# Pacing of the first layer's RMSNorm work for the later prompt tiles inside the input projection

A Trainium2 kernel in raw Bass for eight cores, reviewed for correctness before it was run.

## The reference

~~~python
import jax, jax.numpy as jnp
from jax import lax
import numpy as np
D_MODEL = 1024
BATCH = 8
SEQ = 2048
DEPTH = 2
DEC_BATCH = 128
DEC_SEQ = 8
PAST_LEN = 16384
PAGE_SIZE = 128
MIX_WIDTH = D_MODEL
POOL_WIDTH = MIX_WIDTH // 2
CONV_WIDTH = MIX_WIDTH - POOL_WIDTH
POOL_WINDOWS = (2, 4, 8, 16)
N_POOL_GROUPS = len(POOL_WINDOWS)
POOL_GC = POOL_WIDTH // N_POOL_GROUPS
POOL_BUF = max(POOL_WINDOWS) - 1
CONV_K = 3
CONV_BUF = CONV_K - 1
N_CONV_HEADS = 8
D_FF = 4 * D_MODEL
PLE_DIM = 256
IN_COLS = POOL_WIDTH + 3 * CONV_WIDTH
EPS = 1e-6
kernel_name = "hybrid_pool_shortconv_decoder_step"
def rmsnorm(x, g):
    xf = x.astype(jnp.float32)
    y = xf * lax.rsqrt(jnp.mean(xf * xf, axis=-1, keepdims=True) + EPS)
    return (y * g.astype(jnp.float32)).astype(x.dtype)
def pool_mixer(u, buf, start, pool_w, pool_scale):
    T = u.shape[1]
    ext = jnp.concatenate([buf, u], axis=1)
    extf = ext.astype(jnp.float32)
    cs = jnp.concatenate([jnp.zeros_like(extf[:, :1]), jnp.cumsum(extf, axis=1)], axis=1)
    pos = start + jnp.arange(T)
    L = POOL_BUF
    outs = []
    for g, w in enumerate(POOL_WINDOWS):
        sl = slice(g * POOL_GC, (g + 1) * POOL_GC)
        win_sum = cs[:, L + 1:L + 1 + T, sl] - cs[:, L + 1 - w:L + 1 - w + T, sl]
        cnt = jnp.minimum(w, pos + 1).astype(jnp.float32)
        d = win_sum / cnt[None, :, None] - extf[:, L:, sl]
        outs.append(jnp.einsum('btc,cd->btd', d.astype(u.dtype), pool_w[g]))
    out = jnp.concatenate(outs, axis=-1) * pool_scale
    return out, ext[:, -L:]
def short_conv(v, buf, w, b):
    T = v.shape[1]
    ext = jnp.concatenate([buf, v], axis=1)
    z = b + sum(w[k] * ext[:, k:k + T] for k in range(CONV_K))
    return z, ext[:, -CONV_BUF:]
def trunk(x, p, pool_bufs, conv_bufs, start,
          norm_mix, w_in, pool_w, pool_scale, conv_w, conv_b, w_out,
          norm_mlp, w_up, w_down, norm_ple, w_ple_gate, w_ple_proj, norm_f):
    h = x
    new_pool, new_conv = [], []
    for i in range(DEPTH):
        a = rmsnorm(h, norm_mix[i])
        proj = jnp.einsum('btd,de->bte', a, w_in[i])
        u = proj[..., :POOL_WIDTH]
        bg = proj[..., POOL_WIDTH:POOL_WIDTH + CONV_WIDTH]
        cg = proj[..., POOL_WIDTH + CONV_WIDTH:POOL_WIDTH + 2 * CONV_WIDTH]
        v = proj[..., POOL_WIDTH + 2 * CONV_WIDTH:]
        y_pool, pb = pool_mixer(u, pool_bufs[i], start, pool_w[i], pool_scale[i])
        z, cb = short_conv(cg * v, conv_bufs[i], conv_w[i], conv_b[i])
        y_conv = bg * z
        mix = jnp.concatenate([y_pool, y_conv], axis=-1)
        h = h + jnp.einsum('btm,md->btd', mix, w_out[i])
        m = rmsnorm(h, norm_mlp[i])
        f = jax.nn.relu(jnp.einsum('btd,df->btf', m, w_up[i]))
        h = h + jnp.einsum('btf,fd->btd', f * f, w_down[i])
        gate = jax.nn.sigmoid(jnp.einsum('btd,de->bte', rmsnorm(h, norm_ple[i]), w_ple_gate[i]))
        h = h + gate * jnp.einsum('btq,qd->btd', p[i], w_ple_proj[i])
        new_pool.append(pb)
        new_conv.append(cb)
    return rmsnorm(h, norm_f), jnp.stack(new_pool), jnp.stack(new_conv)
def setup_inputs(seed: int = 0) -> dict:
    key = jax.random.key(seed)
    ks = jax.random.split(key, 24)
    n = lambda k, s, sc=1.0: jax.random.normal(k, s, jnp.float32) * sc
    return {
        "x_prompt": n(ks[0], (BATCH, SEQ, D_MODEL)),
        "x_sample": n(ks[1], (DEC_BATCH, DEC_SEQ, D_MODEL)),
        "state_pool": n(ks[2], (DEPTH, DEC_BATCH, POOL_BUF, POOL_WIDTH)),
        "state_conv": n(ks[3], (DEPTH, DEC_BATCH, CONV_BUF, CONV_WIDTH)),
        "p_prompt": n(ks[4], (DEPTH, BATCH, SEQ, PLE_DIM)),
        "p_sample": n(ks[5], (DEPTH, DEC_BATCH, DEC_SEQ, PLE_DIM)),
        "norm_mix": 1.0 + n(ks[6], (DEPTH, D_MODEL), 0.05),
        "w_in": n(ks[7], (DEPTH, D_MODEL, IN_COLS), D_MODEL ** -0.5),
        "pool_w": n(ks[8], (DEPTH, N_POOL_GROUPS, POOL_GC, POOL_GC), POOL_GC ** -0.5),
        "pool_scale": 1.0 + n(ks[9], (DEPTH, POOL_WIDTH), 0.1),
        "conv_w": n(ks[10], (DEPTH, CONV_K, CONV_WIDTH), CONV_K ** -0.5),
        "conv_b": n(ks[11], (DEPTH, CONV_WIDTH), 0.02),
        "w_out": n(ks[12], (DEPTH, MIX_WIDTH, D_MODEL), MIX_WIDTH ** -0.5),
        "norm_mlp": 1.0 + n(ks[13], (DEPTH, D_MODEL), 0.05),
        "w_up": n(ks[14], (DEPTH, D_MODEL, D_FF), D_MODEL ** -0.5),
        "w_down": n(ks[15], (DEPTH, D_FF, D_MODEL), D_FF ** -0.5),
        "norm_ple": 1.0 + n(ks[16], (DEPTH, D_MODEL), 0.05),
        "w_ple_gate": n(ks[17], (DEPTH, D_MODEL, D_MODEL), D_MODEL ** -0.5),
        "w_ple_proj": n(ks[18], (DEPTH, PLE_DIM, D_MODEL), PLE_DIM ** -0.5),
        "norm_f": 1.0 + n(ks[19], (D_MODEL,), 0.05),
    }
def reference(x_prompt, x_sample, state_pool, state_conv, p_prompt, p_sample,
              norm_mix, w_in, pool_w, pool_scale, conv_w, conv_b, w_out,
              norm_mlp, w_up, w_down, norm_ple, w_ple_gate, w_ple_proj, norm_f):
    weights = (norm_mix, w_in, pool_w, pool_scale, conv_w, conv_b, w_out,
               norm_mlp, w_up, w_down, norm_ple, w_ple_gate, w_ple_proj, norm_f)
    pool0 = jnp.zeros((DEPTH, x_prompt.shape[0], POOL_BUF, POOL_WIDTH), x_prompt.dtype)
    conv0 = jnp.zeros((DEPTH, x_prompt.shape[0], CONV_BUF, CONV_WIDTH), x_prompt.dtype)
    y_prompt, new_pool_prompt, new_conv_prompt = trunk(x_prompt, p_prompt, pool0, conv0, 0, *weights)
    y_sample, new_pool_sample, new_conv_sample = trunk(x_sample, p_sample, state_pool, state_conv, PAST_LEN, *weights)
    return (y_prompt, y_sample, new_pool_prompt, new_conv_prompt, new_pool_sample, new_conv_sample)
~~~

## The kernel before

This version gave wrong values:

~~~text
output 0 (8, 2048, 1024): relative error 7.750e-02 (under 2e-2 is asked for); farthest at (6, 473, 87): 1.0732061862945557 for -0.7099538445472717
output 1 (128, 8, 1024): relative error 5.103e-03 (under 2e-2 is asked for); farthest at (9, 3, 292): -0.08538516610860825 for -0.05844835937023163
output 2 (2, 8, 15, 512): relative error 2.481e-02 (under 2e-2 is asked for); farthest at (0, 1, 8, 47): 3.215911388397217 for 3.423356294631958
output 3 (2, 8, 2, 512): relative error 3.907e-02 (under 2e-2 is asked for); farthest at (0, 3, 1, 123): 10.579270362854004 for 9.645669937133789
output 4 (2, 128, 15, 512): relative error 2.645e-03 (under 2e-2 is asked for); farthest at (1, 112, 13, 284): 1.9951586723327637 for 1.9732463359832764
output 5 (2, 128, 2, 512): relative error 5.190e-03 (under 2e-2 is asked for); farthest at (1, 61, 0, 187): -6.173047065734863 for -6.245102882385254
~~~

~~~python
import numpy as np
from contextlib import ExitStack
import concourse.bass as bass
import concourse.mybir as mybir
from concourse.bass_utils import run_bass_kernel_spmd
F32 = mybir.dt.float32
BF16 = mybir.dt.bfloat16
AF = mybir.ActivationFunctionType
ALU = mybir.AluOpType
NCORES = 8
D = 1024
KT = 8
SEQ = 2048
NS = 128
NSEQ = 16
DSEQ = 8
DEPTH = 2
DFF = 4096
PLE = 256
EPS = 1e-6
POOL_BUF = 15
CONV_BUF = 2
ER = POOL_BUF + DSEQ
CR = CONV_BUF + DSEQ
TW = [512, 512, 512, 512, 128]
TOFF = [0, 512, 1024, 1536, 2048]
NTOK = SEQ + NS
NT = 5
SMP = 4
NSLOT = 9
V_NMIX, V_NMLP, V_NPLE, V_NF, V_PSC, V_CW, V_CB = 0, 16, 32, 48, 56, 64, 88
NVEC = 96
class Ch:
    def __init__(self, name):
        self.name = name
        self.count = 0
        self.sem = None
class Buf:
    __slots__ = ("w", "r", "arena")
    def __init__(self, arena=False):
        self.w = {}
        self.r = {}
        self.arena = arena
def _merge(dst, src):
    for c, v in src.items():
        if dst.get(c, 0) < v:
            dst[c] = v
class Prog:
    ENGS = ["pe", "act", "dve", "pool", "sp"]
    def __init__(self):
        self.engs = {n: Ch(n) for n in self.ENGS}
        self.progs = {n: [] for n in self.ENGS}
        self.waited = {n: {} for n in self.ENGS}
        self.chans = []
        self.barrier = {}
        self.arena_bufs = []
    def chan(self, name):
        c = Ch(name)
        self.chans.append(c)
        return c
    def abuf(self):
        b = Buf(arena=True)
        self.arena_bufs.append(b)
        return b
    def stage_barrier(self):
        for b in self.arena_bufs:
            _merge(self.barrier, b.w)
            _merge(self.barrier, b.r)
    def op(self, eng, fn, reads=(), writes=(), signal=True, chan=None):
        need = {}
        for b in reads:
            _merge(need, b.w)
        for b in writes:
            _merge(need, b.w)
            _merge(need, b.r)
            if b.arena:
                _merge(need, self.barrier)
        waits = []
        wd = self.waited[eng]
        pe_ch = self.engs["pe"]
        for c, v in need.items():
            if eng == "pe" and c is pe_ch:
                continue
            if wd.get(c, 0) < v:
                waits.append((c, v))
                wd[c] = v
        if chan is not None:
            chan.count += 16
            tok = {chan: chan.count}
            sig = (chan, 16)
        else:
            ch = self.engs[eng]
            tok = {ch: ch.count + 1}
            if signal:
                ch.count += 1
                sig = (ch, 1)
            else:
                sig = None
        self.progs[eng].append((waits, fn, sig))
        for b in reads:
            _merge(b.r, tok)
        for b in writes:
            b.w = dict(tok)
            b.r = {}
        return tok
class Agenda:
    def __init__(self):
        self.now = 0.0
        self.items = []
        self.n = 0
    def after(self, ahead, fn):
        self.n += 1
        self.items.append((self.now + ahead, self.n, fn))
    def advance(self, by):
        self.now += by
        while True:
            due = [it for it in self.items if it[0] <= self.now]
            if not due:
                return
            it = min(due, key=lambda z: (z[0], z[1]))
            self.items.remove(it)
            it[2]()
    def drain(self):
        while self.items:
            it = min(self.items, key=lambda z: (z[0], z[1]))
            self.items.remove(it)
            self.now = max(self.now, it[0])
            it[2]()
def build():
    nc = bass.Bass("TRN2", target_bir_lowering=False)
    dt_in = lambda name, shape: nc.dram_tensor(name, shape, F32, kind="ExternalInput").ap()
    dt_out = lambda name, shape: nc.dram_tensor(name, shape, F32, kind="ExternalOutput").ap()
    x_p = dt_in("x_p", [4, 128, KT, 512])
    x_s = dt_in("x_s", [128, KT, NS])
    sp_in = dt_in("sp_in", [DEPTH, 128, 4, NSEQ * POOL_BUF])
    sc_in = dt_in("sc_in", [128, DEPTH, 4, NSEQ * CONV_BUF])
    p_in = dt_in("p_in", [DEPTH, 128, 2, NTOK])
    vecs = dt_in("vecs", [128, NVEC])
    w_in = dt_in("w_in", [DEPTH, 8, 128, KT, 256])
    pool_w = dt_in("pool_w", [DEPTH, 128, 4, 128])
    w_out = dt_in("w_out", [DEPTH, 4, 128, KT, 256])
    w_up = dt_in("w_up", [DEPTH, 16, 128, KT, 256])
    w_down = dt_in("w_down", [DEPTH, 16, 128, KT, 256])
    w_gate = dt_in("w_gate", [DEPTH, 4, 128, KT, 256])
    w_ple = dt_in("w_ple", [DEPTH, 128, 2, D])
    y_p = dt_out("y_p", [4, 128, KT, 512])
    y_s = dt_out("y_s", [128, KT, NS])
    npp = dt_out("npp", [DEPTH, 128, 4, POOL_BUF])
    ncp = dt_out("ncp", [DEPTH, 128, 4, CONV_BUF])
    nps = dt_out("nps", [DEPTH, 128, 4, NSEQ * POOL_BUF])
    ncs = dt_out("ncs", [DEPTH, 128, 4, NSEQ * CONV_BUF])
    P = Prog()
    A = Agenda()
    es = ExitStack()
    with es:
        sb = lambda name, shape, dt: es.enter_context(nc.sbuf_tensor(name, shape, dt))
        h = [sb(f"h{t}", [128, KT, TW[t]], F32) for t in range(NT)]
        xn = [sb(f"xn{t}", [128, KT, TW[t]], BF16) for t in range(NT)]
        fm_all = sb("fm", [128, KT * NTOK], BF16)
        fm = [fm_all[:, KT * TOFF[t]:KT * (TOFF[t] + TW[t])].rearrange("p (k n) -> p k n", k=KT) for t in range(NT)]
        ring = sb("ring", [128, NSLOT, KT * 256], BF16)
        pE = sb("pE", [128, 2176], F32)
        pT = pE[:].bitcast(BF16).rearrange("p (k n) -> p k n", k=2)
        sq = sb("sq", [128, 4, 512], BF16)
        rstd = sb("rstd", [128, 2, 512], F32)
        EH = sb("EH", [128, 4, NSEQ * POOL_BUF], F32)
        CVH = sb("CVH", [128, DEPTH, 4, NSEQ * CONV_BUF], F32)
        carryE = sb("carryE", [128, 4, POOL_BUF], F32)
        carryCV = sb("carryCV", [128, 4, CONV_BUF], F32)
        vec = sb("vec", [128, NVEC], F32)
        ones = sb("ones", [128, 128], BF16)
        invcnt = sb("invcnt", [128, 16], F32)
        pwb = sb("pwb", [128, 4, 128], BF16)
        sqs = sb("sqs", [128, KT, NS], BF16)
        arena = sb("arena", [128, 2600], F32)
        psum = [es.enter_context(nc.psum_tensor(f"ps{i}", [128, 512], F32)) for i in range(8)]
        af = lambda off, n: arena[:, off:off + n]
        E_T = [pE[:, i * 528:(i + 1) * 528] for i in range(4)]
        T_T = [af(0, 528), af(528, 528)]
        CV_T = [af(1056, 516), af(1572, 516)]
        Z_T = af(2088, 512)
        R_T = [af(0, 512), af(512, 512), af(1024, 512), af(1536, 512)]
        G_T = [af(0, 512), af(512, 512)]
        TMP_T = [af(1024, 512), af(1536, 512)]
        yt = [fm_all[:, i * 8192:(i + 1) * 8192].bitcast(F32).rearrange("p (k n) -> p k n", k=KT) for i in range(2)]
        hB = [[Buf() for _ in range(NT)] for _ in range(KT)]
        xnB = [[Buf() for _ in range(NT)] for _ in range(KT)]
        fmB = [[Buf() for _ in range(NT)] for _ in range(KT)]
        psB = [Buf() for _ in range(8)]
        slotB = [Buf() for _ in range(NSLOT)]
        sqB = [Buf() for _ in range(4)]
        sqsB = [Buf() for _ in range(KT)]
        rstdB = [Buf(), Buf()]
        EHB, vecB, onesB, invB, pwbB = [Buf() for _ in range(4)], Buf(), Buf(), Buf(), Buf()
        CVHB = [[Buf() for _ in range(4)] for _ in range(DEPTH)]
        carryEB = [Buf() for _ in range(4)]
        carryCVB = [Buf() for _ in range(4)]
        EB = [P.abuf() for _ in range(4)]
        EhB = [P.abuf() for _ in range(4)]
        TB = [P.abuf() for _ in range(2)]
        CVB = [P.abuf() for _ in range(2)]
        CVhB = [P.abuf() for _ in range(2)]
        ZB = P.abuf()
        RB = [P.abuf() for _ in range(4)]
        GB = [P.abuf() for _ in range(2)]
        TMPB = [P.abuf() for _ in range(2)]
        pTB = P.abuf()
        ytB = [[Buf() for _ in range(KT)] for _ in range(2)]
        st = dict(bank=0, sq=0, norm=0, r=0, g=0, e=0, cv=0)
        reserved = set()
        def rot(key, n):
            i = st[key]
            st[key] = (i + 1) % n
            return i
        def next_bank():
            while True:
                b = rot("bank", 8)
                if b not in reserved:
                    return b
        ring_ch = [P.chan(f"ring{i}") for i in range(NSLOT)]
        x_ch = [P.chan(f"x{i}") for i in range(2 * NT)]
        misc_ch = [P.chan(f"mi{i}") for i in range(3)]
        eh_ch, pw_ch, p_ch = P.chan("eh"), P.chan("pw"), P.chan("p")
        st_ch = [P.chan(f"st{i}") for i in range(4)]
        y_ch = [P.chan(f"y{i}") for i in range(4)]
        def vcol(c):
            return vec[:, c:c + 1]
        wq = []
        for l in range(DEPTH):
            for half in range(2):
                wq += [w_in[l, part * 2 + half] for part in (0, 2, 3, 1)]
            wq += [w_out[l, i] for i in range(4)]
            for q in range(4):
                wq += [w_up[l, q * 4 + i] for i in range(4)] + [w_down[l, q * 4 + i] for i in range(4)]
            wq += [w_gate[l, i] for i in range(4)] + [w_ple[l]]
        ws = dict(issued=0, taken=0, free=[True] * NSLOT, slot={})
        def ws_pump():
            while ws["issued"] < len(wq) and any(ws["free"]):
                i = ws["issued"]
                s_ = ws["free"].index(True)
                ws["slot"][i] = s_
                src = wq[i].rearrange("p a b -> p (a b)")
                gate = [hB[7][min(3, (i - 2) // 2)]] if 4 <= i < NSLOT else []
                P.op("pool", lambda e, s_=s_, src=src: e.dma_start(out=ring[:, s_, :], in_=src),
                     reads=gate, writes=[slotB[s_]], chan=ring_ch[s_])
                ws["free"][s_] = False
                ws["issued"] += 1
        def ws_take():
            i = ws["taken"]
            ws["taken"] += 1
            assert i < ws["issued"], "weight block not yet issued"
            return ws["slot"][i]
        def ws_free(s_):
            ws["free"][s_] = True
            ws_pump()
        def wcol(s_, cc, k):
            o = k * 256 + cc * 128
            return ring[:, s_, o:o + 128]
        def mm(b, o, w, lhs, lB, rhs, rB, start, stop):
            P.op("pe", lambda e: e.matmul(psum[b][:, o:o + w], lhsT=lhs, rhs=rhs, start=start, stop=stop),
                 reads=lB + rB, writes=[psB[b]], signal=stop)
        def proj(s_, cc, act, actB, t):
            b = next_bank()
            for k in range(KT):
                mm(b, 0, TW[t], wcol(s_, cc, k), [slotB[s_]], act[t][:, k, :], [actB[k][t]], k == 0, k == KT - 1)
            return b
        def step(t, n=KT):
            A.advance(n * (TW[t] / 2400.0 + 0.0025))
        def load_x(t):
            src = x_s if t == SMP else x_p[t]
            for hf in range(2):
                ks = slice(hf * 4, hf * 4 + 4)
                P.op("sp", lambda e, src=src, t=t, ks=ks: e.dma_start(out=h[t][:, ks, :], in_=src[:, ks, :]),
                     writes=[hB[k][t] for k in range(hf * 4, hf * 4 + 4)], chan=x_ch[2 * t + hf])
        P.op("pool", lambda e: e.memset(ones[:], 1.0), writes=[onesB])
        P.op("sp", lambda e: e.dma_start(out=vec[:], in_=vecs), writes=[vecB], chan=misc_ch[0])
        load_x(SMP)
        load_x(0)
        P.op("sp", lambda e: e.dma_start(out=EH[:], in_=sp_in[0]), writes=EHB, chan=eh_ch)
        P.op("sp", lambda e: e.dma_start(out=CVH[:], in_=sc_in), writes=CVHB[0] + CVHB[1], chan=misc_ch[1])
        for t in range(1, 4):
            load_x(t)
        ws_pump()
        for i in range(16):
            P.op("pool", lambda e, i=i: e.memset(invcnt[:, i:i + 1], 1.0 / (i + 1)), writes=[invB])
        class Norm:
            def __init__(self, t, gbase, dst, dstB, extra=()):
                self.t, self.gbase, self.dst, self.dstB, self.extra = t, gbase, dst, dstB, list(extra)
                self.tw = TW[t]
                self.b = None
                self.done = 0
            def square(self, k):
                t, tw = self.t, self.tw
                if t == SMP:
                    q = (sqs[:, k, :], sqsB[k])
                else:
                    i = rot("sq", 4)
                    q = (sq[:, i, :], sqB[i])
                P.op("act", lambda e: e.activation(out=q[0], in_=h[t][:, k, :], func=AF.Square),
                     reads=[hB[k][t]], writes=[q[1]])
                return q
            def stat(self, q):
                tw = self.tw
                if self.b is None:
                    self.b = next_bank()
                    reserved.add(self.b)
                b, first, last = self.b, self.done == 0, self.done == KT - 1
                self.done += 1
                P.op("pe", lambda e: e.matmul(psum[b][:, 0:tw], lhsT=ones[:], rhs=q[0], start=first, stop=last),
                     reads=[q[1], onesB], writes=[psB[b]])
                A.now += tw / 2400.0 + 0.0025
                if last:
                    self.finish()
            def finish(self):
                b, tw = self.b, self.tw
                n_ = rot("norm", 2)
                self.n = n_
                P.op("act", lambda e: e.activation(out=rstd[:, n_, 0:tw], in_=psum[b][:, 0:tw], func=AF.Ln, scale=1.0 / D, bias=EPS),
                     reads=[psB[b]], writes=[rstdB[n_]])
                P.op("act", lambda e: e.activation(out=rstd[:, n_, 0:tw], in_=rstd[:, n_, 0:tw], func=AF.Exp, scale=-0.5),
                     reads=[rstdB[n_]], writes=[rstdB[n_]])
                reserved.discard(b)
            def apply(self, k):
                t, tw, n_ = self.t, self.tw, self.n
                P.op("dve", lambda e: e.scalar_tensor_tensor(out=self.dst[:, k, 0:tw], in0=h[t][:, k, :], scalar=vcol(self.gbase + k),
                                                             in1=rstd[:, n_, 0:tw], op0=ALU.mult, op1=ALU.mult),
                     reads=[hB[k][t], rstdB[n_], vecB], writes=[self.dstB[k]] + self.extra)
            def whole(self):
                for k in range(KT):
                    self.stat(self.square(k))
                for k in range(KT):
                    self.apply(k)
            def follow(self, k, lag=2.2, then=None):
                q = self.square(k)
                def later():
                    self.stat(q)
                    if self.done == KT:
                        def spread(i):
                            def f_():
                                self.apply(i)
                                self.apply(i + 1)
                                if i + 2 == KT and then is not None:
                                    then()
                            return f_
                        for i in range(0, KT, 2):
                            A.after(0.6 + i * 0.45, spread(i))
                A.after(lag, later)
        def to_xn(t, gbase):
            return Norm(t, gbase, xn[t], [xnB[k][t] for k in range(KT)])
        def u_unit(l, s_, g, t):
            smp = t == SMP
            tw = TW[t]
            i = rot("e", 4)
            E = E_T[i]
            if smp:
                ev = E[:, 0:NSEQ * ER].rearrange("p (s r) -> p s r", r=ER)
                P.op("pool", lambda e: e.tensor_copy(out=ev[:, :, 0:POOL_BUF], in_=EH[:, g, :].rearrange("p (s r) -> p s r", r=POOL_BUF)),
                     reads=[EHB[g]], writes=[EhB[i]])
            elif t == 0:
                P.op("pool", lambda e: e.memset(E[:, 0:POOL_BUF], 0.0), writes=[EhB[i]])
            else:
                P.op("pool", lambda e: e.tensor_copy(out=E[:, 0:POOL_BUF], in_=carryE[:, g, :]),
                     reads=[carryEB[g]], writes=[EhB[i]])
            b = proj(s_, g % 2, xn, xnB, t)
            if smp:
                tok = lambda T: T[:, 0:NSEQ * ER].rearrange("p (s r) -> p s r", r=ER)[:, :, POOL_BUF:ER]
                P.op("act", lambda e: e.activation(out=tok(E), in_=psum[b][:, 0:tw].rearrange("p (s r) -> p s r", r=DSEQ), func=AF.Copy),
                     reads=[psB[b]], writes=[EB[i]])
                P.op("pool", lambda e: e.tensor_copy(out=EH[:, g, :].rearrange("p (s r) -> p s r", r=POOL_BUF), in_=ev[:, :, DSEQ:ER]),
                     reads=[EB[i], EhB[i]], writes=[EHB[g]])
                n = NSEQ * ER
                out = fm[t][:, g, :].rearrange("p (s r) -> p s r", r=DSEQ)
            else:
                tok = lambda T: T[:, POOL_BUF:POOL_BUF + tw]
                P.op("act", lambda e: e.activation(out=tok(E), in_=psum[b][:, 0:tw], func=AF.Copy),
                     reads=[psB[b]], writes=[EB[i]])
                P.op("pool", lambda e: e.tensor_copy(out=carryE[:, g, :], in_=E[:, tw:tw + POOL_BUF]),
                     reads=[EB[i]], writes=[carryEB[g]])
                n = POOL_BUF + tw
                out = fm[t][:, g, :]
            step(t)
            src, srcB = E, [EB[i], EhB[i]]
            for L in range(1, g + 2):
                sh = 1 << (L - 1)
                v = (1 << L) - 1
                ti = (L - 1) % 2
                P.op("dve", lambda e, T=T_T[ti], src=src, v=v, sh=sh: e.tensor_tensor(
                    out=T[:, v:n], in0=src[:, v:n], in1=src[:, v - sh:n - sh], op=ALU.add),
                    reads=srcB, writes=[TB[ti]])
                src, srcB = T_T[ti], [TB[ti]]
            w_ = 2 << g
            P.op("dve", lambda e: e.scalar_tensor_tensor(out=out, in0=tok(src), scalar=1.0 / w_, in1=tok(E), op0=ALU.mult, op1=ALU.subtract),
                 reads=srcB + [EB[i]], writes=[fmB[g][t]])
            if t == 0:
                nfix = w_ - 1
                P.op("dve", lambda e: e.tensor_tensor(out=src[:, POOL_BUF:POOL_BUF + nfix], in0=src[:, POOL_BUF:POOL_BUF + nfix], in1=invcnt[:, 0:nfix], op=ALU.mult),
                     reads=srcB + [invB], writes=srcB)
                P.op("dve", lambda e: e.tensor_tensor(out=out[:, 0:nfix], in0=src[:, POOL_BUF:POOL_BUF + nfix], in1=E[:, POOL_BUF:POOL_BUF + nfix], op=ALU.subtract),
                     reads=srcB + [EB[i]], writes=[fmB[g][t]])
        def conv_units(l, sc, sv, sbb, j, t):
            smp = t == SMP
            tw = TW[t]
            i = rot("cv", 2)
            CV = CV_T[i]
            if smp:
                cv3 = CV[:, 0:NSEQ * CR].rearrange("p (s r) -> p s r", r=CR)
                hist = CVH[:, l, j, :].rearrange("p (s r) -> p s r", r=CONV_BUF)
                P.op("pool", lambda e: e.tensor_copy(out=cv3[:, :, 0:CONV_BUF], in_=hist), reads=[CVHB[l][j]], writes=[CVhB[i]])
                n = NSEQ * CR
                tok = lambda T, o: T[:, 0:n].rearrange("p (s r) -> p s r", r=CR)[:, :, o:o + DSEQ]
                flat = lambda T: T.rearrange("p (s r) -> p s r", r=DSEQ)
            else:
                if t == 0:
                    P.op("pool", lambda e: e.memset(CV[:, 0:CONV_BUF], 0.0), writes=[CVhB[i]])
                else:
                    P.op("pool", lambda e: e.tensor_copy(out=CV[:, 0:CONV_BUF], in_=carryCV[:, j, :]), reads=[carryCVB[j]], writes=[CVhB[i]])
                n = CONV_BUF + tw
                tok = lambda T, o: T[:, o:o + tw]
                flat = lambda T: T
            b = proj(sc, j % 2, xn, xnB, t)
            P.op("act", lambda e: e.activation(out=tok(CV, CONV_BUF), in_=flat(psum[b][:, 0:tw]), func=AF.Copy), reads=[psB[b]], writes=[CVB[i]])
            step(t)
            b2 = proj(sv, j % 2, xn, xnB, t)
            P.op("dve", lambda e: e.tensor_tensor(out=tok(CV, CONV_BUF), in0=tok(CV, CONV_BUF), in1=flat(psum[b2][:, 0:tw]), op=ALU.mult),
                 reads=[CVB[i], psB[b2]], writes=[CVB[i]])
            if smp:
                P.op("pool", lambda e: e.tensor_copy(out=hist, in_=cv3[:, :, DSEQ:CR]), reads=[CVB[i]], writes=[CVHB[l][j]])
            else:
                P.op("pool", lambda e: e.tensor_copy(out=carryCV[:, j, :], in_=CV[:, tw:tw + CONV_BUF]), reads=[CVB[i]], writes=[carryCVB[j]])
            m = n - CONV_BUF
            cw = V_CW + l * 12 + j
            P.op("act", lambda e: e.activation(out=Z_T[:, 0:m], in_=CV[:, 2:n], func=AF.Identity, scale=vcol(cw + 8), bias=vcol(V_CB + l * 4 + j)),
                 reads=[CVB[i], CVhB[i], vecB], writes=[ZB])
            for o in (1, 0):
                P.op("dve", lambda e, o=o: e.scalar_tensor_tensor(out=Z_T[:, 0:m], in0=CV[:, o:o + m], scalar=vcol(cw + 4 * o), in1=Z_T[:, 0:m],
                                                                  op0=ALU.mult, op1=ALU.add),
                     reads=[CVB[i], CVhB[i], vecB, ZB], writes=[ZB])
            step(t)
            b3 = proj(sbb, j % 2, xn, xnB, t)
            P.op("dve", lambda e: e.tensor_tensor(out=flat(fm[t][:, 4 + j, :]), in0=tok(Z_T, 0), in1=flat(psum[b3][:, 0:tw]), op=ALU.mult),
                 reads=[ZB, psB[b3]], writes=[fmB[4 + j][t]])
            step(t)
        def in_proj(l, order):
            for half in range(2):
                su, sc, sv, sb_ = [ws_take() for _ in range(4)]
                gs = [2 * half, 2 * half + 1]
                todo = list(order)
                if l == 0 and half == 0:
                    first, todo = order[:2], order[2:]
                    for t in first:
                        to_xn(t, V_NMIX).whole()
                        for g in gs:
                            u_unit(l, su, g, t)
                    for t in first:
                        for g in gs:
                            conv_units(l, sc, sv, sb_, g, t)
                        if t == first[0]:
                            for n_, t2 in enumerate(todo):
                                nm = to_xn(t2, V_NMIX)
                                for k in range(KT):
                                    A.after(1.0 + 13.8 * n_ + 0.5 * k, lambda nm=nm, k=k: nm.follow(k))
                for t in todo:
                    if half == 1 and t == order[-1]:
                        fold(l)
                    for g in gs:
                        u_unit(l, su, g, t)
                        conv_units(l, sc, sv, sb_, g, t)
                for s_ in (su, sc, sv, sb_):
                    ws_free(s_)
            P.op("sp", lambda e: e.dma_start(out=npp[l], in_=carryE[:]), reads=carryEB, chan=st_ch[0])
            P.op("sp", lambda e: e.dma_start(out=ncp[l], in_=carryCV[:]), reads=carryCVB, chan=st_ch[1])
            P.op("sp", lambda e: e.dma_start(out=nps[l], in_=EH[:]), reads=EHB, chan=st_ch[2])
            P.op("sp", lambda e: e.dma_start(out=ncs[l], in_=CVH[:, l]), reads=CVHB[l], chan=st_ch[3])
            if l + 1 < DEPTH:
                P.op("sp", lambda e: e.dma_start(out=EH[:], in_=sp_in[l + 1]), writes=EHB, chan=eh_ch)
        so = []
        def load_pool_w(l):
            P.op("sp", lambda e: e.dma_start(out=Z_T, in_=pool_w[l].rearrange("p a b -> p (a b)")), writes=[ZB], chan=pw_ch)
            for g in range(4):
                P.op("dve", lambda e, g=g: e.tensor_scalar(out=pwb[:, g, :], in0=Z_T[:, g * 128:(g + 1) * 128], scalar1=vcol(V_PSC + l * 4 + g), scalar2=None, op0=ALU.mult),
                     reads=[ZB, vecB], writes=[pwbB])
        def fold(l):
            so[:] = [ws_take() for _ in range(4)]
            def fold_mm():
                for s_ in so:
                    for gp in range(2):
                        b = next_bank()
                        for gg in range(2):
                            g = 2 * gp + gg
                            P.op("pe", lambda e, b=b, g=g, gg=gg, s_=s_: e.matmul(psum[b][:, gg * 256:gg * 256 + 256], lhsT=pwb[:, g, :], rhs=ring[:, s_, g * 256:g * 256 + 256], start=True, stop=True),
                                 reads=[pwbB, slotB[s_]], writes=[psB[b]], signal=(gg == 1))
                        P.op("act", lambda e, b=b, gp=gp, s_=s_: e.activation(out=ring[:, s_, gp * 512:gp * 512 + 512], in_=psum[b][:], func=AF.Copy),
                             reads=[psB[b]], writes=[slotB[s_]])
            A.after(4.0, fold_mm)
        def res_unit(s_, cc, c, t):
            b = proj(s_, cc, fm, fmB, t)
            tw = TW[t]
            P.op("dve", lambda e: e.tensor_tensor(out=h[t][:, c, :], in0=h[t][:, c, :], in1=psum[b][:, 0:tw], op=ALU.add),
                 reads=[psB[b], hB[c][t]], writes=[hB[c][t]])
        def res_tiles(slots, gbase):
            for t in range(NT):
                nm = to_xn(t, gbase)
                for c in range(KT):
                    res_unit(slots[c // 2], c % 2, c, t)
                    nm.follow(c)
                    step(t)
            for s_ in slots:
                ws_free(s_)
        def up_unit(s_, cc, c, t):
            b = proj(s_, cc, xn, xnB, t)
            tw = TW[t]
            i = rot("r", 4)
            P.op("act", lambda e: e.activation(out=R_T[i][:, 0:tw], in_=psum[b][:, 0:tw], func=AF.Relu), reads=[psB[b]], writes=[RB[i]])
            P.op("dve", lambda e: e.tensor_tensor(out=fm[t][:, c, :], in0=R_T[i][:, 0:tw], in1=R_T[i][:, 0:tw], op=ALU.mult),
                 reads=[RB[i]], writes=[fmB[c][t]])
            step(t)
        def gate_unit(s_, cc, sp_, c, t):
            tw = TW[t]
            b1 = proj(s_, cc, xn, xnB, t)
            b2 = next_bank()
            for kk in range(2):
                mm(b2, 0, tw, ring[:, sp_, kk * D + c * 128:kk * D + c * 128 + 128], [slotB[sp_]],
                   pT[:, kk, TOFF[t]:TOFF[t] + tw], [pTB], kk == 0, kk == 1)
            i = rot("g", 2)
            P.op("act", lambda e: e.activation(out=G_T[i][:, 0:tw], in_=psum[b1][:, 0:tw], func=AF.Sigmoid), reads=[psB[b1]], writes=[GB[i]])
            P.op("dve", lambda e: e.tensor_tensor(out=TMP_T[i][:, 0:tw], in0=G_T[i][:, 0:tw], in1=psum[b2][:, 0:tw], op=ALU.mult),
                 reads=[GB[i], psB[b2]], writes=[TMPB[i]])
            P.op("dve", lambda e: e.tensor_tensor(out=h[t][:, c, :], in0=h[t][:, c, :], in1=TMP_T[i][:, 0:tw], op=ALU.add),
                 reads=[TMPB[i], hB[c][t]], writes=[hB[c][t]])
        def store_y(t):
            i = t % 2
            dst = y_s if t == SMP else y_p[t]
            tw = TW[t]
            for hf in range(2):
                ks = slice(hf * 4, hf * 4 + 4)
                P.op("sp", lambda e, ks=ks: e.dma_start(out=dst[:, ks, :], in_=yt[i][:, ks, 0:tw]),
                     reads=ytB[i][ks], chan=y_ch[2 * i + hf])
        load_pool_w(0)
        for l in range(DEPTH):
            P.stage_barrier()
            in_proj(l, [SMP, 0, 1, 2, 3] if l == 0 else [0, 1, 2, 3, SMP])
            res_tiles(list(so), V_NMLP + l * 8)
            P.stage_barrier()
            P.op("pool", lambda e, l=l: e.dma_start(out=pT, in_=p_in[l]), writes=[pTB], chan=p_ch)
            for q in range(4):
                su = [ws_take() for _ in range(4)]
                for i, s_ in enumerate(su):
                    waves = [[0, 1, 2], [3, 4]] if q == 0 and i == 0 else None
                    if waves:
                        for wv in waves:
                            for cc in range(2):
                                for t in wv:
                                    up_unit(s_, cc, 2 * i + cc, t)
                    else:
                        for cc in range(2):
                            for t in range(NT):
                                up_unit(s_, cc, 2 * i + cc, t)
                    ws_free(s_)
                sd = [ws_take() for _ in range(4)]
                if q == 2 and l + 1 < DEPTH:
                    load_pool_w(l + 1)
                if q < 3:
                    for i, s_ in enumerate(sd):
                        for cc in range(2):
                            for t in range(NT):
                                res_unit(s_, cc, 2 * i + cc, t)
                                step(t)
                        ws_free(s_)
                else:
                    res_tiles(sd, V_NPLE + l * 8)
            sg = [ws_take() for _ in range(4)]
            sp_ = ws_take()
            last = l == DEPTH - 1
            for t in range(NT):
                if last:
                    i = t % 2
                    nm = Norm(t, V_NF, yt[i], ytB[i], extra=[fmB[k][t2] for k in range(KT) for t2 in range(NT)] if t < 2 else ())
                else:
                    nm = to_xn(t, V_NMIX + (l + 1) * 8)
                for c in range(KT):
                    gate_unit(sg[c // 2], c % 2, sp_, c, t)
                    nm.follow(c, lag=3.0, then=(lambda t=t: store_y(t)) if last else None)
                    step(t, 10)
            for s_ in sg + [sp_]:
                ws_free(s_)
        A.drain()
        assert ws["taken"] == len(wq) and ws["issued"] == len(wq), (ws["taken"], ws["issued"], len(wq))
        final_waits = [(c, c.count) for c in st_ch + y_ch if c.count > 0]
        all_ch = list(P.engs.values()) + P.chans
        for c in all_ch:
            c.sem = es.enter_context(nc.semaphore(c.name))
        block = es.enter_context(nc.Block())
        def replay(name, e, tail=()):
            for waits, fn, sig in P.progs[name]:
                for c, v in waits:
                    e.wait_ge(c.sem, v)
                ins = fn(e)
                if sig is not None:
                    ins.then_inc(sig[0].sem, sig[1])
            for c, v in tail:
                e.wait_ge(c.sem, v)
        @block.tensor
        def _(e):
            replay("pe", e)
        @block.scalar
        def _(e):
            replay("act", e)
        @block.vector
        def _(e):
            replay("dve", e)
        @block.gpsimd
        def _(e):
            replay("pool", e)
        @block.sync
        def _(e):
            replay("sp", e, tail=final_waits)
    return nc
_NC = None
def kernel(x_prompt, x_sample, state_pool, state_conv, p_prompt, p_sample,
           norm_mix, w_in, pool_w, pool_scale, conv_w, conv_b, w_out,
           norm_mlp, w_up, w_down, norm_ple, w_ple_gate, w_ple_proj, norm_f):
    global _NC
    f = lambda a: np.ascontiguousarray(np.asarray(a, dtype=np.float32))
    if _NC is None:
        _NC = build()
    nc = _NC
    vecs = np.concatenate([
        f(norm_mix).reshape(16, 128), f(norm_mlp).reshape(16, 128), f(norm_ple).reshape(16, 128),
        f(norm_f).reshape(8, 128), f(pool_scale).reshape(8, 128), f(conv_w).reshape(24, 128),
        f(conv_b).reshape(8, 128)], axis=0)
    def blocks(w):
        w = f(w)
        l, kk, n = w.shape
        w = w.reshape(l, kk // 1024, KT, 128, n // 256, 256)
        return f(w.transpose(0, 1, 4, 3, 2, 5).reshape(l, kk // 1024 * (n // 256), 128, KT, 256))
    shared = dict(vecs=f(vecs.T), w_in=blocks(w_in), w_out=blocks(w_out), w_up=blocks(w_up), w_down=blocks(w_down),
                  w_gate=blocks(w_ple_gate), pool_w=f(f(pool_w).transpose(0, 3, 1, 2)),
                  w_ple=f(f(w_ple_proj).reshape(DEPTH, 2, 128, D).transpose(0, 2, 1, 3)))
    x_prompt, x_sample = f(x_prompt), f(x_sample)
    state_pool, state_conv = f(state_pool), f(state_conv)
    p_prompt, p_sample = f(p_prompt), f(p_sample)
    in_maps = []
    for c in range(NCORES):
        ss = slice(c * NSEQ, (c + 1) * NSEQ)
        m = dict(shared)
        m["x_p"] = f(x_prompt[c].reshape(4, 512, KT, 128).transpose(0, 3, 2, 1))
        m["x_s"] = f(x_sample[ss].reshape(NS, KT, 128).transpose(2, 1, 0))
        m["sp_in"] = f(state_pool[:, ss].reshape(DEPTH, NSEQ * POOL_BUF, 4, 128).transpose(0, 3, 2, 1))
        m["sc_in"] = f(state_conv[:, ss].reshape(DEPTH, NSEQ * CONV_BUF, 4, 128).transpose(3, 0, 2, 1))
        pt = np.concatenate([p_prompt[:, c], p_sample[:, ss].reshape(DEPTH, NS, PLE)], axis=1)
        m["p_in"] = f(pt.reshape(DEPTH, NTOK, 2, 128).transpose(0, 3, 2, 1))
        in_maps.append(m)
    res = run_bass_kernel_spmd(nc, in_maps, core_ids=list(range(NCORES)))
    R = res.results
    y_prompt = np.stack([R[c]["y_p"].transpose(0, 3, 2, 1).reshape(SEQ, D) for c in range(NCORES)], axis=0)
    y_sample = np.concatenate([R[c]["y_s"].transpose(2, 1, 0).reshape(NSEQ, DSEQ, D) for c in range(NCORES)], axis=0)
    rows = lambda a: a.transpose(0, 3, 2, 1)
    new_pool_prompt = np.stack([rows(R[c]["npp"]).reshape(DEPTH, POOL_BUF, 512) for c in range(NCORES)], axis=1)
    new_conv_prompt = np.stack([rows(R[c]["ncp"]).reshape(DEPTH, CONV_BUF, 512) for c in range(NCORES)], axis=1)
    new_pool_sample = np.concatenate([rows(R[c]["nps"]).reshape(DEPTH, NSEQ, POOL_BUF, 512) for c in range(NCORES)], axis=1)
    new_conv_sample = np.concatenate([rows(R[c]["ncs"]).reshape(DEPTH, NSEQ, CONV_BUF, 512) for c in range(NCORES)], axis=1)
    return (y_prompt.astype(np.float32), y_sample.astype(np.float32), new_pool_prompt.astype(np.float32),
            new_conv_prompt.astype(np.float32), new_pool_sample.astype(np.float32), new_conv_sample.astype(np.float32))
~~~

## The change

In layer 0 the norms of prompt tiles 1, 2 and 3 are not run up front. They are placed on the agenda so that their squares, ones-matmuls and scalings slip in between the projections of earlier tiles. The squares of one tile are now spaced 0.8 µs apart on the agenda clock instead of 0.5 µs. With a 2.2 µs lag before each statistics matmul, about three squares are then outstanding over the four `sq` slots.

~~~diff
--- before.py
+++ after.py
@@ -457,9 +457,9 @@
                         if t == first[0]:
                             for n_, t2 in enumerate(todo):
                                 nm = to_xn(t2, V_NMIX)
                                 for k in range(KT):
-                                    A.after(1.0 + 13.8 * n_ + 0.5 * k, lambda nm=nm, k=k: nm.follow(k))
+                                    A.after(1.0 + 13.8 * n_ + 0.8 * k, lambda nm=nm, k=k: nm.follow(k))
                 for t in todo:
                     if half == 1 and t == order[-1]:
                         fold(l)
                     for g in gs:
~~~

## The check

The check is the build for the chip, then a run in the instruction-level simulator with its race detector on. The run must end, and the outputs must be finite and agree with the reference within bounds. The ways it can end:

A. it passes
B. a data race: two accesses to the same memory (SBUF, PSUM or DRAM) that nothing orders, a PSUM bank conflict among them
C. a semaphore race: a wait that different increments can meet, or an increment or clear that is not ordered with a wait and can change what the wait sees
D. deadlock or hang: instructions wait on each other for ever, whether the build finds the cycle, the simulator stops, or the run times out
E. NaN or inf turns up in an output or on the way
F. wrong values: finite, but they differ from the reference by more than the check allows
G. a read of memory that was never written or still holds another tile's data, or an access out of bounds
H. the build refuses the kernel: no space, an operand or instruction that the hardware rules do not allow, or a check of the builder such as low-precision accumulation
I. the chip stops the program with an error

## The review, before the run

The agenda decides only the order in which operations are emitted. `Prog.op` derives its waits from that order. A consumer emitted before its producer therefore gets no wait and reads whatever the memory holds. Two orders matter here: each `stat(k)` must precede the square that reuses its `sq` slot, and all eight `apply(k)` of a tile must precede the first `proj` on that tile.

**Clock.** `step(t)` for a 512-wide tile advances 8 × 0.21583 = 1.7267. Each `stat` adds 0.2158 to `A.now`. `after` counts from the current `now`, not from the item's due time. After the items are queued, only `conv_units` of tile 0 for two heads remains before `u_unit(l, su, g, t)` with t = 1. That is six steps.

**Tile 1, spacing 0.8, due at 1.0, 1.8, … 6.6:**
- Step 1, now 1.727: square 0 into slot 0, its stat due at 3.927.
- Step 2, now 3.453: squares 1, 2, 3 into slots 1, 2, 3, their stats due at 5.653.
- Step 3, now 5.18: stat 0 (now 5.396), square 4 into slot 0, square 5 into slot 1. Stat 1 is not due until 5.653, so slot 1 is overwritten first.
- Step 4, now 7.123: stats 1, 2, 3 (now 7.770), squares 6 and 7 with stats due at 9.970, then stats 4 and 5 (now 8.202).
- Step 5, now 9.928: nothing is due, since 9.970 is just missed.
- Step 6, now 11.655: stats 6 and 7, `finish`, now 12.087. The four `spread` items land at 12.687, 13.587, 14.487 and 15.387.

**Least trusted place: the first `proj` of tile 1.** After step 6 the code emits `b = proj(s_, g % 2, xn, xnB, t)` for t = 1, and no `apply` of tile 1 has been emitted. `xnB[k][1].w` is empty, so the matmuls wait for no norm. `xn[1]` is its own SBUF tensor and nothing wrote it earlier, so it still holds the simulator's NaN fill.

The next step emits only applies 0–3, so the `sc` projection of head 0 also reads unwritten k = 4–7. NaN enters `E`, `CV` and `fm[1]` channels 0 and 4, and `w_out` then spreads it over all of `h[1]` and into `y_p`.

Tile 2 is late too. Its spreads fall at about 26.5, 27.4, 28.3 and 29.2, while its first `proj` is emitted at 27.63 with k = 4–7 unwritten. Tile 3 is just in time: its last spread is at 43.01 and its eighth step reaches 43.17.

**Cross-check with spacing 0.5.** The same trace puts tile 1's spreads at 9.23 to 11.93, and step 6 reaches 12.087. All applies are emitted in time. Squares 4–7 overwrite squares 0–3 before their stats. This gives finite but wrong norms, which matches the reported errors in the prompt outputs and the clean sample outputs.

**Numerics.** Even without the late applies, stat 1 would sum square 5 twice and omit square 1 in tiles 1, 2 and 3, so the `rstd` error is reduced but not removed.

**Checked and found safe:**
- Races: the late `apply` waits on `xnB[k].r`, the PE token, so the early read is ordered against the write. Square 5 waits for square 1, and stat 1 waits for square 5.
- PSUM: the statistics bank stays in `reserved` from its first stat to `finish`, and `start=first` opens it once.
- `rstd`: its two slots rotate, and tile 1's applies end well before tile 2's finish.
- Semaphores: counts come from `op` and every wait targets an already issued token, so there is no cycle. DMA channels still step by 16.
- Weight ring: the `ws_take`/`ws_free` order does not depend on the agenda clock.
- `fold` is queued in half 1 with its 4.0 delay and is not touched.
- Shapes, dtypes and SBUF space are unchanged.

The tool could name the cause (a never-written read) rather than the symptom. The raw buffers carry no tile ownership, so NaN is the likelier report.

Chances: A 2%, B 2%, C 1%, D 1%, E 66%, F 7%, G 20%, H 1%, I 0%.

Forecast: E.

## The result

The version read memory that it had not written, or went out of bounds.

~~~text
RuntimeError: Attempt to read data for sbuf tensor xn1 (id: 12) accessed memory that's uninitialized
~~~

## The repair

A later version passed the same check. Against the failing version:

~~~diff
--- before.py
+++ after.py
@@ -112,14 +112,15 @@
         self.n += 1
         self.items.append((self.now + ahead, self.n, fn))
     def advance(self, by):
-        self.now += by
-        while True:
-            due = [it for it in self.items if it[0] <= self.now]
-            if not due:
-                return
-            it = min(due, key=lambda z: (z[0], z[1]))
+        to = self.now + by
+        while self.items:
+            it = min(self.items, key=lambda z: (z[0], z[1]))
+            if it[0] > to:
+                break
             self.items.remove(it)
+            self.now = it[0]
             it[2]()
+        self.now = to
     def drain(self):
         while self.items:
             it = min(self.items, key=lambda z: (z[0], z[1]))
@@ -259,7 +260,10 @@
         def mm(b, o, w, lhs, lB, rhs, rB, start, stop):
             P.op("pe", lambda e: e.matmul(psum[b][:, o:o + w], lhsT=lhs, rhs=rhs, start=start, stop=stop),
                  reads=lB + rB, writes=[psB[b]], signal=stop)
-        def proj(s_, cc, act, actB, t):
+        held = set()
+        xn_is = [None] * NT
+        def proj(s_, cc, act, actB, t, want=None):
+            assert want is None or xn_is[t] == want, "activations not yet normalized"
             b = next_bank()
             for k in range(KT):
                 mm(b, 0, TW[t], wcol(s_, cc, k), [slotB[s_]], act[t][:, k, :], [actB[k][t]], k == 0, k == KT - 1)
@@ -296,6 +300,8 @@
                 else:
                     i = rot("sq", 4)
                     q = (sq[:, i, :], sqB[i])
+                assert q[1] not in held, "squares not yet summed"
+                held.add(q[1])
                 P.op("act", lambda e: e.activation(out=q[0], in_=h[t][:, k, :], func=AF.Square),
                      reads=[hB[k][t]], writes=[q[1]])
                 return q
@@ -305,10 +311,10 @@
                     self.b = next_bank()
                     reserved.add(self.b)
                 b, first, last = self.b, self.done == 0, self.done == KT - 1
+                held.discard(q[1])
                 self.done += 1
                 P.op("pe", lambda e: e.matmul(psum[b][:, 0:tw], lhsT=ones[:], rhs=q[0], start=first, stop=last),
                      reads=[q[1], onesB], writes=[psB[b]])
-                A.now += tw / 2400.0 + 0.0025
                 if last:
                     self.finish()
             def finish(self):
@@ -325,6 +331,8 @@
                 P.op("dve", lambda e: e.scalar_tensor_tensor(out=self.dst[:, k, 0:tw], in0=h[t][:, k, :], scalar=vcol(self.gbase + k),
                                                              in1=rstd[:, n_, 0:tw], op0=ALU.mult, op1=ALU.mult),
                      reads=[hB[k][t], rstdB[n_], vecB], writes=[self.dstB[k]] + self.extra)
+                if k == KT - 1 and self.dst is xn[t]:
+                    xn_is[t] = self.gbase
             def whole(self):
                 for k in range(KT):
                     self.stat(self.square(k))
@@ -361,7 +369,7 @@
             else:
                 P.op("pool", lambda e: e.tensor_copy(out=E[:, 0:POOL_BUF], in_=carryE[:, g, :]),
                      reads=[carryEB[g]], writes=[EhB[i]])
-            b = proj(s_, g % 2, xn, xnB, t)
+            b = proj(s_, g % 2, xn, xnB, t, V_NMIX + l * 8)
             if smp:
                 tok = lambda T: T[:, 0:NSEQ * ER].rearrange("p (s r) -> p s r", r=ER)[:, :, POOL_BUF:ER]
                 P.op("act", lambda e: e.activation(out=tok(E), in_=psum[b][:, 0:tw].rearrange("p (s r) -> p s r", r=DSEQ), func=AF.Copy),
@@ -417,10 +425,10 @@
                 n = CONV_BUF + tw
                 tok = lambda T, o: T[:, o:o + tw]
                 flat = lambda T: T
-            b = proj(sc, j % 2, xn, xnB, t)
+            b = proj(sc, j % 2, xn, xnB, t, V_NMIX + l * 8)
             P.op("act", lambda e: e.activation(out=tok(CV, CONV_BUF), in_=flat(psum[b][:, 0:tw]), func=AF.Copy), reads=[psB[b]], writes=[CVB[i]])
             step(t)
-            b2 = proj(sv, j % 2, xn, xnB, t)
+            b2 = proj(sv, j % 2, xn, xnB, t, V_NMIX + l * 8)
             P.op("dve", lambda e: e.tensor_tensor(out=tok(CV, CONV_BUF), in0=tok(CV, CONV_BUF), in1=flat(psum[b2][:, 0:tw]), op=ALU.mult),
                  reads=[CVB[i], psB[b2]], writes=[CVB[i]])
             if smp:
@@ -436,7 +444,7 @@
                                                                   op0=ALU.mult, op1=ALU.add),
                      reads=[CVB[i], CVhB[i], vecB, ZB], writes=[ZB])
             step(t)
-            b3 = proj(sbb, j % 2, xn, xnB, t)
+            b3 = proj(sbb, j % 2, xn, xnB, t, V_NMIX + l * 8)
             P.op("dve", lambda e: e.tensor_tensor(out=flat(fm[t][:, 4 + j, :]), in0=tok(Z_T, 0), in1=flat(psum[b3][:, 0:tw]), op=ALU.mult),
                  reads=[ZB, psB[b3]], writes=[fmB[4 + j][t]])
             step(t)
@@ -458,9 +466,9 @@
                             for n_, t2 in enumerate(todo):
                                 nm = to_xn(t2, V_NMIX)
                                 for k in range(KT):
-                                    A.after(1.0 + 13.8 * n_ + 0.8 * k, lambda nm=nm, k=k: nm.follow(k))
+                                    A.after(1.0 + 13.8 * n_ + 0.6 * k, lambda nm=nm, k=k: nm.follow(k, lag=1.3))
                 for t in todo:
-                    if half == 1 and t == order[-1]:
+                    if half == 1 and t == 3:
                         fold(l)
                     for g in gs:
                         u_unit(l, su, g, t)
@@ -506,17 +514,17 @@
                     step(t)
             for s_ in slots:
                 ws_free(s_)
-        def up_unit(s_, cc, c, t):
-            b = proj(s_, cc, xn, xnB, t)
+        def up_unit(l, s_, cc, c, t):
+            b = proj(s_, cc, xn, xnB, t, V_NMLP + l * 8)
             tw = TW[t]
             i = rot("r", 4)
             P.op("act", lambda e: e.activation(out=R_T[i][:, 0:tw], in_=psum[b][:, 0:tw], func=AF.Relu), reads=[psB[b]], writes=[RB[i]])
             P.op("dve", lambda e: e.tensor_tensor(out=fm[t][:, c, :], in0=R_T[i][:, 0:tw], in1=R_T[i][:, 0:tw], op=ALU.mult),
                  reads=[RB[i]], writes=[fmB[c][t]])
             step(t)
-        def gate_unit(s_, cc, sp_, c, t):
+        def gate_unit(l, s_, cc, sp_, c, t):
             tw = TW[t]
-            b1 = proj(s_, cc, xn, xnB, t)
+            b1 = proj(s_, cc, xn, xnB, t, V_NPLE + l * 8)
             b2 = next_bank()
             for kk in range(2):
                 mm(b2, 0, tw, ring[:, sp_, kk * D + c * 128:kk * D + c * 128 + 128], [slotB[sp_]],
@@ -550,11 +558,11 @@
                         for wv in waves:
                             for cc in range(2):
                                 for t in wv:
-                                    up_unit(s_, cc, 2 * i + cc, t)
+                                    up_unit(l, s_, cc, 2 * i + cc, t)
                     else:
                         for cc in range(2):
                             for t in range(NT):
-                                up_unit(s_, cc, 2 * i + cc, t)
+                                up_unit(l, s_, cc, 2 * i + cc, t)
                     ws_free(s_)
                 sd = [ws_take() for _ in range(4)]
                 if q == 2 and l + 1 < DEPTH:
@@ -578,7 +586,7 @@
                 else:
                     nm = to_xn(t, V_NMIX + (l + 1) * 8)
                 for c in range(KT):
-                    gate_unit(sg[c // 2], c % 2, sp_, c, t)
+                    gate_unit(l, sg[c // 2], c % 2, sp_, c, t)
                     nm.follow(c, lag=3.0, then=(lambda t=t: store_y(t)) if last else None)
                     step(t, 10)
             for s_ in sg + [sp_]:
~~~

## Which parts matter

Each of these was run through the same check:

- only the part of the repair at lines 115 to 262 (from `self.now += by`) of the failing version: read memory that it had not written, or went out of bounds, as before
- the repair without its part at lines 299 to 311 (from `P.op("act", lambda e: e.activation(out=q[0], in_=h[t][:, k, :], func=A`) of the failing version: passed the check
- the repair without its part at lines 328 to 364 (from `def whole(self):`) of the failing version: was refused by the build ("AssertionError: activations not yet normalized /   line 547, in build: in_proj(l, [SMP, 0, 1, 2, 3] if l == 0 else [0, 1, 2, 3, SMP]) /   line 462, in in_proj: conv_units(l, sc, sv, sb_, g, t)")
- the repair without its part at lines 420 to 463 (from `b = proj(sc, j % 2, xn, xnB, t)`) of the failing version: was refused by the build ("AssertionError: activations not yet normalized /   line 549, in build: in_proj(l, [SMP, 0, 1, 2, 3] if l == 0 else [0, 1, 2, 3, SMP]) /   line 474, in in_proj: u_unit(l, su, g, t)")

## Why

The fault is in the order of emission. `Prog.op` derives waits from operations already emitted, so a `proj` emitted before the `apply` calls that fill its input gets no wait on them.

Take the moment tile 1's squares are queued as time 0. Six steps of 1.727 µs remain, the two `conv_units` of tile 0, before `u_unit` of tile 1 emits its `proj`.

The changed line makes the squares due at 1.0, 1.8, … 6.6. The old `advance` adds the whole step before it fires anything, so `self.now + ahead` counts the 2.2 lag from the end of the step, or later by 0.216 for each `stat` already fired in it. Squares 6 and 7 fire in step 4 at 7.770, so their statistics are due at 9.970. Step 5 ends at 9.928 and just misses them. Step 6 emits both and moves the clock to 12.087, and the `spread` items land at 12.687 to 15.387. No `apply` of tile 1 exists when the first `proj` reads `xn[1]`. That tensor had never been written, hence the message on `xn1`.

A second defect is visible in the same trace. Square 5 goes into `sq` slot 1 before stat 1, due at 5.653, has read it. Spacing 0.5 had several such overwrites, but its last `spread` at 11.933 beat step 6 at 12.087. That version read no unwritten memory and gave wrong values.

**What cures it.** Two changes work together.

- The new `advance` fires each item at its own due time. Alone, with 0.8 and 2.2, stat 7 falls at 8.8. The spreads then fall at 9.62, 10.52, 11.42 and 12.32 against a `proj` at 10.36. The run of that part fails as before, which fits.
- `0.6 * k` with `lag=1.3` puts stat 7 at 6.5 and the last spread at 9.8, before 10.36. By the same count tile 2 ends at 23.6 against 24.17 and tile 3 at 37.4 against 37.99. Without the part that holds this line, the build stops at "activations not yet normalized", in the `u_unit` of the `todo` loop.

With the new timing but the old `advance`, square 6 (due 4.6) would still overwrite slot 2 before stat 2 (due 4.753). By the arithmetic that sums square 6 twice and omits square 2, and the `held` check, if kept, would refuse the build; not run.

**What does not cure it.** The `want`/`xn_is` assertion and the `held` set are guards: they change no instruction and only turn a bad order into a refusal. The repair passed without the part holding the `held` checks and the removal of `A.now += tw / 2400.0 + 0.0025`. Leaving out the part that sets `xn_is` merely makes the guard fire falsely.

`t == 3` for `fold` has nothing to do with this message, but it appears to remove a separate fault. In layer 1, `order[-1]` is `SMP`. Its eight steps total 8 × 0.447 = 3.57, less than the 4.0 delay. `fold_mm` is therefore emitted only after the first `res_unit` (tile 0, c = 0) has read the unfolded `w_out`. The earlier version's worst point, (6, 473, 87), lies in exactly that tile and channel block. No run separates this line from the spacing change, so its share of the cure is not settled.

## On a chip

Yes. The code emits no wait of the early matmuls on the norm, so TensorE would read whatever bytes `xn1` held and carry wrong numbers or NaN into the prompt outputs. This rests on the code; nothing shown says what those bytes would be, or that the chip would report anything.

## The review in hindsight

The review found the cause: it counted six steps against the due times and showed that no `apply` of tile 1 precedes `b = proj(s_, g % 2, xn, xnB, t)`. It even named the tensor, `xn[1]`.

It then chose E, at 66% against 20% for G. The step that went wrong is "The raw buffers carry no tile ownership, so NaN is the likelier report." That assumed the simulator would let the read through and flag a NaN later. A read of never-written memory needs no tile ownership to be detected, and G names that event directly; any NaN could only come after it.

A smaller flaw is that `fold` is listed as safe because it is "not touched". Eight steps of the 128-wide tile give 3.57 µs against a delay of 4.0, so in layer 1 the first residual unit precedes the fold. The same kind of count used for tile 1 would have shown it, although it did not cause this failure.

## What to carry to other kernels

Where waits are derived from emission order, a delay tuned on a build-time clock is a correctness parameter. Recount every producer's emission against its first consumer, and every slot's reader against its next writer. A scheduler that advances in whole steps stretches lags to step boundaries, so widening one spacing can remove some slot overwrites, leave another, and push the last producer past its consumer. An assertion at the consumer that the producer has been emitted turns such a mistake into a build refusal, as a run above shows.
